# A change to a kernel

A Trainium2 kernel in Tile. Each change is traced through the code before it is run; then its result is given, and at the end why.

## The inputs

From the reference program:

~~~python
D_MODEL = 1024
BATCH = 1
SEQ = 512
DEPTH = 2
DEC_BATCH = 8
DEC_SEQ = 1
PAST_LEN = 1024
PAGE_SIZE = 128
N_AB = (DEPTH + 1) // 2
N_C = DEPTH // 2
D_INNER = 2 * D_MODEL
SSM_HEAD_DIM = 64
SSM_HEADS = D_INNER // SSM_HEAD_DIM
SSM_GROUPS = 4
SSM_STATE = 128
SSM_CONV = 4
SSM_CHUNK = 128
CONV_DIM = D_INNER + 2 * SSM_GROUPS * SSM_STATE
NSA_HEADS = 16
NSA_KV = 2
NSA_HPG = NSA_HEADS // NSA_KV
NSA_HEAD_DIM = 64
CMP_LEN = 32
CMP_STRIDE = 16
CMP_HIDDEN = 128
SLC_LEN = 64
SLC_TOPN = 16
WINDOW = 512
Q_BLOCK = 128
ROPE_THETA = 10000.0
FORCE_SCORE = 1e4
D_CONF = D_MODEL
CONF_CONV = 31
D_FF = 2816
FFN_CONV = 3
EPS = 1e-6
PROJ_SPLITS = (D_INNER, CONV_DIM, SSM_HEADS, NSA_HEADS * NSA_HEAD_DIM,
               2 * NSA_KV * NSA_HEAD_DIM, 2 * NSA_KV * NSA_HEAD_DIM, 2 * NSA_KV * NSA_HEAD_DIM,
               3 * NSA_HEADS)
D_PROJ = sum(PROJ_SPLITS)
D_MIX0 = D_INNER + NSA_HEADS * NSA_HEAD_DIM
kernel_name = 'hybrid_ssd_nsa_conformer_convffn_step'
~~~

The reference program's inputs, by name, type and shape:

~~~text
x_prompt: float32 [1, 512, 1024]
x_sample: float32 [8, 1, 1024]
state_ssm: float32 [1, 8, 32, 64, 128]
state_ssm_conv: float32 [1, 8, 3, 3072]
cache_cmp: float32 [1, 80, 128, 2, 2, 64]
cache_slc: float32 [1, 80, 128, 2, 2, 64]
cache_win: float32 [1, 8, 512, 2, 2, 64]
state_conf_conv: float32 [1, 8, 30, 1024]
state_ffn_conv: float32 [2, 8, 2, 5632]
page_table: int32 [8, 8]
norm_g: float32 [2, 4, 1024]
ab_w_in: float32 [1, 1024, 6992]
ab_conv_w: float32 [1, 4, 3072]
ab_conv_b: float32 [1, 3072]
ab_dt_bias: float32 [1, 32]
ab_a_log: float32 [1, 32]
ab_d_skip: float32 [1, 32]
ab_ssm_norm: float32 [1, 2048]
ab_cmp_pe: float32 [1, 2, 32, 64]
ab_cmp_w1: float32 [1, 2, 2048, 128]
ab_cmp_b1: float32 [1, 2, 128]
ab_cmp_w2: float32 [1, 2, 128, 64]
ab_cmp_b2: float32 [1, 2, 64]
ab_w_out: float32 [1, 3072, 1024]
c_w_pw1: float32 [1, 1024, 2048]
c_b_pw1: float32 [1, 2048]
c_dw_w: float32 [1, 31, 1024]
c_dw_b: float32 [1, 1024]
c_ln_g: float32 [1, 1024]
c_ln_b: float32 [1, 1024]
c_w_pw2: float32 [1, 1024, 1024]
c_b_pw2: float32 [1, 1024]
ffn_w_up: float32 [2, 1024, 5632]
ffn_conv_w: float32 [2, 3, 5632]
ffn_conv_b: float32 [2, 5632]
ffn_w_down: float32 [2, 2816, 1024]
~~~

## The kernel

This version passes the check below. Parts that the changes do not touch are left out, as marked.

~~~python
import math
from contextlib import ExitStack
import numpy as np
import concourse.bass as bass
import concourse.bacc as bacc
import concourse.tile as tile
from concourse import mybir
from concourse._compat import with_exitstack
F32 = mybir.dt.float32
F32R = mybir.dt.float32r
I32 = mybir.dt.int32
AF = mybir.ActivationFunctionType
# ... lines 13 to 15 left out
DRAM = bass.MemoryType.DRAM
D = 1024
KD = 8
S = 512
NB = 8
T = S + NB
PAST = 1024
HALF = ((0, 256), (256, 520))
HEADS = 32
EPS = 1e-6
DFF = 2816
NPAIR = 22
NPHYS = 80
DOWN_GROUPS = ((0, 4), (4, 8), (8, 11), (11, 14), (14, 18), (18, 22))
# ... lines 30 to 35 stand in the diff
def _vec_layout():
    off = 0
    for name, n in (("ng", 64), ("sw", 96), ("sb", 24), ("sn", 16), ("dsk", 16), ("cb1", 2), ("cb2", 2),
                    ("dtb", 1), ("alog", 1), ("bp1", 16), ("dww", 248), ("dwb", 8), ("lng", 8),
                    ("lnb", 8), ("bp2", 8), ("fw", 264), ("fb", 88)):
# ... lines 41 to 53 left out
def _constants():
# ... lines 55 to 62 left out
    sw = np.zeros((128, 128))
# ... lines 64 to 89 left out
def _layout(i):
    A = np.ascontiguousarray
# ... lines 92 to 113 left out
    out["vec"] = A(np.concatenate([v[n] for n in VEC], 1))
    w = i["ab_w_in"][0]
    z0, x0, d0, q0, k0, g0 = 0, 2048, 5120, 5152, 6176, 6944
    zeros = np.zeros((D, 32), w.dtype)
    parts = [w[:, k0:k0 + 768], w[:, q0:q0 + 1024],
             w[:, d0:d0 + 32], zeros, w[:, g0:g0 + 48], zeros[:, :16]]
    for g in range(4):
        parts += [w[:, x0 + 512 * g:x0 + 512 * g + 512], w[:, x0 + 2048 + 128 * g:x0 + 2176 + 128 * g],
# ... lines 122 to 128 stand in the diff
    w = i["c_w_pw1"][0].reshape(KD, 128, 2, 8, 128)
    out["w_pw1"] = A(w.transpose(3, 1, 2, 0, 4)).reshape(8, 128, 2048)
    out["w_pw2"] = A(i["c_w_pw2"][0])
    out["h_sc"] = A(i["state_ssm_conv"][0].reshape(NB, 3, 24, 128).transpose(3, 2, 1, 0)).reshape(128, 24 * 24)
    out["h_cf"] = A(i["state_conf_conv"][0].reshape(NB, 30, 8, 128).transpose(3, 2, 1, 0)).reshape(128, 8 * 240)
    out["h_ff"] = A(i["state_ffn_conv"].reshape(2, NB, 2, 44, 128).transpose(0, 4, 3, 2, 1)).reshape(2, 128, 44 * 16)
    out["st"] = A(i["state_ssm"][0].reshape(NB, 4, 4, 128, 128).transpose(1, 3, 2, 0, 4)).reshape(4, 128, 4096)
    c = i["cache_cmp"][0].reshape(NPHYS, 8, 8, 2, 2, 2, 64)
    out["c_cmp"] = A(c.transpose(0, 3, 6, 4, 5, 2, 1)).reshape(NPHYS * 128, 256)
    c = i["cache_slc"][0].reshape(NPHYS, 128, 2, 128)
# ... lines 139 to 157 left out
def _unpack(o):
    A = np.ascontiguousarray
    y = o["o_y"].reshape(128, KD, T).transpose(2, 1, 0).reshape(T, D)
    yp, ys = A(y[:S])[None], A(y[S:])[:, None]
# ... lines 162 to 180 left out
def step_kernel(ctx: ExitStack, tc: tile.TileContext, I, O, stage=99, dbg=None):
    nc = tc.nc
    cp = ctx.enter_context(tc.tile_pool(name="cp", bufs=1))
    P = {"bk": ctx.enter_context(tc.tile_pool(name="bk", bufs=2)),
         "xp": ctx.enter_context(tc.tile_pool(name="xp", bufs=1))}
    P["raw"] = ctx.enter_context(tc.tile_pool(name="raw", bufs=3, side="right"))
    dp = ctx.enter_context(tc.tile_pool(name="dp", bufs=1, space=DRAM))
# ... lines 188 to 190 left out
    def V(name, j=0):
        o, n = VEC[name]
        return vec[:, o + j:o + j + 1]
# ... lines 194 to 196 left out
    ones = cp.tile([128, 128], F32, name="ones")
# ... lines 198 to 200 left out
    ident, tri = cst0[:, 0:128], cst0[:, 128:256]
    epsT = cp.tile([128, 1], F32, name="epsT")
    nc.vector.memset(epsT, EPS)
    def split(hi, lo, src):
        nc.scalar.activation(hi, src, AF.Copy)
        nc.vector.tensor_sub(lo, src, hi.bitcast(F32))
    def wload(src, n, name, tag):
        res = []
        for j in range(n):
            raw = P["raw"].tile([128, 1024], F32, tag="raw", name="raw_" + name)
            nc.sync.dma_start(raw, src[:, j * 1024:j * 1024 + 1024])
            pool = P["w" + tag]
            hi = pool.tile([128, 1024], F32R, tag="h", name="wh_" + name)
            lo = pool.tile([128, 1024], F32R, tag="l", name="wl_" + name)
            split(hi, lo, raw)
            res.append((hi, lo))
        return res
    def mm3(ps, w, wc, xh, xl, first, last):
        hi, lo = w
        nc.tensor.matmul(ps, hi[:, wc], xh, start=first, stop=False)
        nc.tensor.matmul(ps, hi[:, wc], xl, start=False, stop=False)
        nc.tensor.matmul(ps, lo[:, wc], xh, start=False, stop=last)
    def dense(ps, w, x, hf, c0, c1):
        xh, xl = x[hf]
        cs = slice(c0 - X0[hf], c1 - X0[hf])
        for k in range(KD):
            mm3(ps, w, slice(k * 128, k * 128 + 128), xh[:, k, cs], xl[:, k, cs], k == 0, k == KD - 1)
    def sumsq(wk, ps, src, ks):
# ... lines 229 to 248 stand in the diff
            nc.vector.scalar_tensor_tensor(xf[:, :c1 - c0], src(k), V("ng", (l * 4 + i) * 8 + k), r,
                                           op0=ALU.mult, op1=ALU.mult)
            split(xh[:, k], xl[:, k], xf[:, :c1 - c0])
    def hrows(hf):
        return lambda k: h[:, k, X0[hf]:HALF[hf][1]]
# ... lines 254 to 261 stand in the diff
                                           op0=ALU.mult, op1=ALU.mult)
            nc.vector.tensor_add(h[:, k, c0:c1], h[:, k, c0:c1], t[:, :c1 - c0])
    def acc_half(psp, ws, rhs, f, first, bias=None):
        for m in range(KD):
            ps = psp(f.shape[2])
            for j, (w, (xh, xl)) in enumerate(zip(ws, rhs)):
                mm3(ps, w, slice(m * 128, m * 128 + 128), xh, xl, j == 0, j == len(ws) - 1)
            if not first:
                nc.vector.tensor_add(f[:, m], ps, f[:, m])
            elif bias is None:
                nc.scalar.activation(f[:, m], ps, AF.Copy)
            else:
                nc.scalar.activation(f[:, m], ps, AF.Identity, bias=bias(m))
    def new_x(name, hf):
        n = HALF[hf][1] - X0[hf]
        return tuple(P["xp"].tile([128, KD, n], F32R, tag="x%d%s" % (hf, p), name="x%d%s%s" % (hf, p, name))
                     for p in "hl")
    def new_acc(hf):
        n = HALF[hf][1] - HALF[hf][0]
        return P["fa"].tile([128, KD, n], F32, tag="facc%d" % hf, name="facc%d" % hf)
    def dn(n):
        return P["fp"].tile([128, 512], F32, tag="dn", name="dn", bufs=3)[:, :n]
    def ns(n):
        return P["fp"].tile([128, 512], F32, tag="ns", name="ns", bufs=1)[:, :n]
    def ffn(l, x, after):
        fu = P["fp"]
        facc = {}
        with tc.tile_pool(name="fk%d" % l, bufs=2) as fk:
# ... lines 290 to 339 left out
            last = len(DOWN_GROUPS) - 1
            for gi, (m0, m1) in enumerate(DOWN_GROUPS):
# ... lines 342 to 351 left out
                wd = [wload(I["w_down"][l, m * 128:m * 128 + 128, :], 1, "dn", "d")[0] for m in range(m0, m1)]
                if gi == last:
                    wu = [up(m) for m in range(*skew)]
                for hf in range(2):
                    if gi == last:
                        for m in range(*skew):
                            g[m] = pair(m, (hf,), wu[m - skew[0]], g.get(m))
                    down(wd, [g[m] for m in range(m0, m1)], hf, gi == 0)
# ... lines 360 to 375 stand in the diff
        bk = P["bk"]
        with tc.tile_pool(name="ck", bufs=2) as ck:
            hp = ck.tile([128, 8, NB], F32, name="chp", bufs=1)
            dw = VV("dww").rearrange("p (j m) -> p j m", j=31)
            nc.gpsimd.dma_start(O["o_ch"], I["h_cf"])
            for n in range(2):
                hist = ck.tile([128, 4, 30, NB], F32, tag="chist", name="chist", bufs=1)
                nc.gpsimd.dma_start(hist.rearrange("p a b c -> p (a b c)"), I["h_cf"][:, n * 960:n * 960 + 960])
                nc.gpsimd.tensor_mul(hist, hist, dw[:, 0:30, 4 * n:4 * n + 4].rearrange("p j m -> p m j")[:, :, :, None]
                                     .to_broadcast([128, 4, 30, NB]))
# ... lines 386 to 391 left out
            cv = ck.tile([128, KD, T], F32, name="cv", bufs=1)
            glu = {}
            def gated(m, hfs, ws):
                if m not in glu:
                    glu[m] = ck.tile([128, 30 + T], F32, tag="glu", name="glu", bufs=NGLU)
                    nc.gpsimd.memset(glu[m][:, 0:30], 0.0)
                for s in range(2):
                    ps = fu.tile([128, 1024], F32, tag="up", name="pw1", bufs=2)
                    for hf in hfs:
                        c0, c1 = HALF[hf]
                        dense(ps[:, 256 + c0:256 + c1], ws[s], x, hf, c0, c1)
                    r0, r1 = HALF[hfs[0]][0], HALF[hfs[-1]][1]
                    u = ps[:, 256 + r0:256 + r1]
                    if s == 0:
                        pa = u
                    else:
                        g = glu[m][:, 30 + r0:30 + r1]
                        nc.scalar.activation(g, u, AF.Sigmoid, bias=V("bp1", 8 + m))
                        nc.vector.scalar_tensor_tensor(g, pa, V("bp1", m), g, op0=ALU.add, op1=ALU.mult)
            def conv(m):
# ... lines 412 to 418 left out
                for d in range(taps):
                    n = (30 - d) * 8 + m
                    dh = ck.tile([128, 128], F32R, tag="dh", name="dh", bufs=3)
# ... lines 422 to 450 left out
            for hf, (c0, c1) in enumerate(HALF):
                n = c1 - c0
                y[hf] = new_x("c", hf)
                ps = ns(n)
                for k in range(KD):
                    nc.tensor.matmul(ps, ones, cv[:, k, c0:c1], start=k == 0, stop=k == KD - 1)
                nmu = bk.tile([128, 266], F32, tag="lnv", name="nmu", bufs=1)[:, :n]
                nc.scalar.activation(nmu, ps, AF.Copy, scale=-1.0 / D)
# ... lines 459 to 466 stand in the diff
                    t2 = bk.tile([128, 266], F32, tag="sq", name="sl", bufs=2)[:, :n]
                    nc.scalar.activation(t2, t, AF.Silu, bias=V("lnb", k), scale=V("lng", k))
                    split(y[hf][0][:, k, 0:n], y[hf][1][:, k, 0:n], t2)
            ws = [wload(I["w_pw2"][k * 128:k * 128 + 128, :], 1, "pw2", "u" if k < 4 else "d")[0] for k in range(8)]
            for hf, (c0, c1) in enumerate(HALF):
                f = new_acc(hf)
# ... lines 473 to 479 stand in the diff
            return mp.tile([128, 512], F32, tag="acc", name="acc", bufs=2)[:, :n]
# ... lines 481 to 494 stand in the diff
        ax = ExitStack()
        ap = ax.enter_context(tc.tile_pool(name="ma", bufs=1))
        KH = [ap.tile([128, 1184], F32R, name="KH%d" % g) for g in range(2)]
        KL = [ap.tile([128, 1184], F32R, name="KL%d" % g) for g in range(2)]
        VB = ap.tile([128, 2, 4, 2, 128], F32R, name="VB")
        VC = ap.tile([32, 2, 128], F32R, name="VC")
        vcS = ap.tile([64, NB, 128], F32, name="vcS")
        vnew = ap.tile([64, 128], F32, name="vnew")
        PT = ap.tile([128, 13, 128], F32, name="PT")
        pnT = ap.tile([64, 128], F32, name="pnT")
        idx = ap.tile([128, 64], I32, name="idx")
        p1 = ExitStack()
        tp = p1.enter_context(tc.tile_pool(name="mt", bufs=2))
        x = []
        for hf in range(2):
# ... lines 510 to 535 left out
        for hf in range(2):
            prenorm(P["bk"], lambda n: gen(n, "ns"), hf, lambda k: x[hf][:, k, 0:HALF[hf][1] - X0[hf]], 0, 0, x_in)
        def gather(dst, src, n):
# ... lines 539 to 546 left out
        def dense_rope(mt, name, scale):
            raw = tp.tile([128, T], F32, tag="raw", name=name)
            dst = tp.tile([128, T], F32, tag="rot", name=name + "r")
            for ps, c0, c1 in dense2(mt, name):
                n = c1 - c0
                nc.scalar.activation(raw[:, c0:c1], ps, AF.Copy, scale=scale)
                sw = gen(n, "swap")
# ... lines 554 to 565 left out
        def kv_tile(mt):
# ... lines 567 to 574 left out
            if mt < 2:
                for g in range(2):
                    src = kt[g * 64:g * 64 + 64, 0:S].rearrange("p (c j r) -> p r j c", c=32, j=8)
# ... lines 578 to 600 left out
        bias = tp.tile([128, 2], F32, name="cbias", bufs=1)
# ... lines 602 to 640 left out
        def compress(b):
# ... lines 642 to 644 left out
            cv = ccb.rearrange("p n (v g j c) -> p v j g n c", v=2, g=2, j=8)
            for kv in range(2):
# ... lines 647 to 660 left out
                if kv == 0:
                    nc.tensor.matmul(ps, w2[:, 0:128], hid.rearrange("p g c -> p (g c)"), start=True, stop=True)
                    for g in range(2):
                        sl = slice(g * 64, g * 64 + 64)
                        nc.scalar.activation(kcS[sl, b], ps[sl, g * 64:g * 64 + 64], AF.Identity,
                                             bias=V("cb2", 0)[sl], scale=0.5)
# ... lines 667 to 678 left out
        for ps, c0, c1 in dense2(14, "dtg"):
            nc.scalar.activation(dtg[:, c0:c1], ps, AF.Copy)
        gt = tp.tile([128, 5, 48], F32, name="gt", bufs=1)
        ps = gen(512, "gatesT").rearrange("p (b r) -> p b r", r=64)
# ... lines 683 to 695 left out
        nc.sync.dma_start(hist.rearrange("p a b c -> p (a b c)"), I["h_sc"])
        nc.gpsimd.dma_start(O["o_sh"], I["h_sc"])
        swv = VV("sw").rearrange("p (j m) -> p j m", j=4)
        nc.gpsimd.tensor_mul(hist, hist, swv[:, 0:3, :].rearrange("p j m -> p m j")[:, :, :, None]
                             .to_broadcast([128, 24, 3, NB]))
        nc.vector.tensor_reduce(hp, hist.rearrange("p m j b -> p m b j"), axis=AX.X, op=ALU.add)
        stg = ap.tile([128, 24, 11], F32, name="sstg", bufs=1)
# ... lines 703 to 716 stand in the diff
                                                   op0=ALU.mult, op1=ALU.add)
                nc.vector.tensor_add(c[:, S:T], c[:, S:T], hp[:, m])
                u = c
# ... lines 720 to 732 stand in the diff
        rows = av[:, 0]
        nc.vector.tensor_scalar(v, dtg[0:32], V("dtb")[0:32], None, op0=ALU.add)
        nc.scalar.activation(e, v, AF.Abs)
        nc.scalar.activation(e, e, AF.Exp, scale=-1.0)
        nc.vector.tensor_scalar_add(t, e, 2.0)
# ... lines 738 to 740 left out
        nc.vector.tensor_scalar(t, z, 1.0 / 17, 1.0 / 15, op0=ALU.mult, op1=ALU.add)
# ... lines 742 to 750 left out
        nc.vector.tensor_scalar(e, t, aneg, None, op0=ALU.mult)
        nc.vector.tensor_scalar_mul(z, t, 0.25)
        for c in range(4):
            sl = slice(c * 128, c * 128 + 128)
            nc.vector.tensor_tensor_scan(rows[:, sl], ones[0:32], e[:, sl], 0.0, op0=ALU.mult, op1=ALU.add)
        nc.vector.tensor_copy(rows[:, S:T], e[:, S:T])
        nc.vector.tensor_copy(rows[:, T:528], z[:, S:T])
        nc.sync.dma_start(d_rows, rows)
        ps = gen(256, "rowsT").rearrange("p (a c h) -> p a c h", a=2, c=4)
# ... lines 760 to 766 stand in the diff
        p1.close()
        bp = ExitStack()
        tp = bp.enter_context(tc.tile_pool(name="mb", bufs=2))
        identr = tp.tile([128, 128], F32R, name="identr", bufs=1)
        nc.vector.tensor_copy(identr, ident)
        om, nm_ = CST["maskc"]
        masks = tp.tile([128, 384], F32R, name="masks", bufs=1)
        nc.gpsimd.dma_start(masks, I["cst"][:, om:om + 384])
        maskc, maskd = masks[:, 0:128], masks[:, 128:384]
        def attention(hg):
# ... lines 777 to 779 left out
            for b in range(4):
                nw = 128 * (b + 1)
                QS = tp.tile([128, 4, 128], F32R, tag="QS", name="QS")
                for par in range(2):
                    sl, ot = slice(par * 64, par * 64 + 64), slice(64 - par * 64, 128 - par * 64)
                    src = qh[sl, :, b * 128:b * 128 + 128]
# ... lines 786 to 789 left out
                def scores():
                    return mp.tile([128, 512], F32, tag="sc", name="sc", bufs=3)
# ... lines 792 to 796 left out
                sc = scores()
# ... lines 798 to 811 left out
                mx = tp.tile([128, 3, 4, 2], F32, tag="mx", name="mx", bufs=2)
                Ps = []
                for hh in range(4):
                    if b < 2:
                        sc = scores()
# ... lines 817 to 827 left out
                    else:
                        sv = []
                        for r in range(2):
                            sc = scores()[:, 0:nw]
                            product(sc, hh, 640 * r, 640 * r + nw)
                            nc.tensor.matmul(sc[:, nw - 128:nw], identr, maskd[:, 0:128], start=False, stop=True)
                            nc.vector.tensor_reduce(mx[:, 0, hh, r:r + 1], sc, axis=AX.X, op=ALU.max)
                            nc.vector.tensor_scalar_mul(mx[:, 0, hh, r:r + 1], mx[:, 0, hh, r:r + 1], -1.0)
                            sv.append(sc)
                    pt = tp.tile([128, 2, 512], F32, tag="pt", name="pt", bufs=5)
                    for r in range(2):
                        nc.scalar.activation(pt[:, r, 0:nw], sv[r], AF.Exp, bias=mx[:, 0, hh, r:r + 1],
                                             accum_out=mx[:, 1, hh, r:r + 1])
                    Ps.append(pt)
                nc.vector.reciprocal(mx[:, 2], mx[:, 1])
# ... lines 843 to 850 stand in the diff
                        blocks.append(([p[:, r, n * 128:n * 128 + 128] for p in Ps], 128, VB[:, 1 - r, n, g]))
                po = gen(512, "po")
                for n, (ps4, kn, vb) in enumerate(blocks):
                    pT = gen(512, "pT")
                    for hh in range(4):
                        nc.tensor.transpose(pT[0:kn, hh * 128:hh * 128 + 128], ps4[hh], ident)
                    th = tp.tile([128, 512], F32R, tag="pth", name="pth", bufs=2)
# ... lines 858 to 864 stand in the diff
                for par in range(2):
                    a = po[0:64].rearrange("p (j r k) -> p r j k", j=2, r=2)[:, par]
# ... lines 867 to 933 stand in the diff
                zt = tp.tile([128, T], F32, tag="zt", name="zt", bufs=2)
# ... lines 935 to 941 stand in the diff
                nc.scalar.activation(dec, cl, AF.Exp)
# ... lines 943 to 949 stand in the diff
                for c in range(4):
                    nc.tensor.transpose(ps[:, c * 128:c * 128 + 128], xs[:, c * 128:c * 128 + 128], ident)
                pv = ps.rearrange("p (c h d) -> p c h d", h=2, d=64)
                nc.vector.tensor_mul(xdt, pv, dtT[:, :, hh2][:, :, :, None].to_broadcast([128, 4, 2, 64]))
                nc.vector.tensor_mul(xde, pv, te[:, :, :, None].to_broadcast([128, 4, 2, 64]))
                hst = tp.tile([128, 4, 128], F32, tag="hst", name="hst", bufs=2)
                ps = gen(512, "states")
                for c in range(4):
                    nc.tensor.matmul(ps[:, c * 128:c * 128 + 128], BT[:, c], xde[:, c].rearrange("p h d -> p (h d)"),
                                     start=True, stop=True)
                nc.scalar.activation(hst.rearrange("p c k -> p (c k)"), ps, AF.Copy)
                for c in range(1, 4):
                    for r in range(2):
                        ks = slice(r * 64, r * 64 + 64)
# ... lines 964 to 982 stand in the diff
                nc.vector.scalar_tensor_tensor(y[:, t, 0:S], xs[:, 0:S], V("dsk", 4 * g + t), pd,
                                               op0=ALU.mult, op1=ALU.add)
                tt = tp.tile([128, 384], F32, tag="yt", name="yt", bufs=2)
# ... lines 986 to 1024 stand in the diff
        qa = T1([128, NB, 16], "qa")
        nc.vector.memset(qa, 0.0)
        for g in range(2):
            for r in range(2):
                dst = qa[g * 64:g * 64 + 64].rearrange("p b (g j r) -> p g r j b", g=2, r=2)[:, g, r]
                nc.vector.tensor_copy(dst, qs[r * 64:r * 64 + 64, 4 * g:4 * g + 4])
        sc = [mp.tile([128, 512], F32, tag="sc", name="scS", bufs=3) for _ in range(3)]
        s_c = gen(80, "s_c")
# ... lines 1033 to 1055 left out
        mx = T1([128, 3], "mxs")
# ... lines 1057 to 1067 left out
        ps = gen(128, "pcT")
        nc.tensor.transpose(ps[0:64], pc, ident)
        nc.vector.tensor_copy(pcT, ps[0:64])
        ps = gen(17, "imp")
# ... lines 1072 to 1074 left out
        ps = gen(17, "impg")
# ... lines 1076 to 1111 left out
        ps = gen(256, "pT0")
        nc.tensor.transpose(ps[0:64, 0:128], pc, ident)
        nc.tensor.transpose(ps[0:64, 128:256], pnd.rearrange("p a b -> p (a b)"), ident)
        nc.vector.tensor_copy(PT[0:64, 12], ps[0:64, 0:128])
        nc.vector.tensor_copy(pnT, ps[0:64, 128:256])
        for n in range(3):
            ps = gen(512, "pTs")
            for k in range(4):
                o = (n * 4 + k) * 128
                nc.tensor.transpose(ps[:, k * 128:k * 128 + 128], pk[:, o:o + 128], ident)
            nc.scalar.activation(PT[:, 4 * n:4 * n + 4].rearrange("p a b -> p (a b)"), ps, AF.Copy)
# ... lines 1123 to 1132 stand in the diff
                    for pg in range(4):
                        gather(vt[:, pg], I["c_sv"], b * 8 + n * 4 + pg)
# ... lines 1135 to 1174 stand in the diff
        x, after = boundary("c", 1, 1, 1, 2)
        conformer(x2, after)
        _, after = boundary("d", 1, 3)
        ffn(1, x, after)
    else:
        nc.sync.dma_start(O["o_y"], h.rearrange("p a b -> p (a b)"))
_ARGS = ["x_prompt", "x_sample", "state_ssm", "state_ssm_conv", "cache_cmp", "cache_slc", "cache_win",
         "state_conf_conv", "state_ffn_conv", "page_table", "norm_g", "ab_w_in", "ab_conv_w", "ab_conv_b",
         "ab_dt_bias", "ab_a_log", "ab_d_skip", "ab_ssm_norm", "ab_cmp_pe", "ab_cmp_w1", "ab_cmp_b1",
         "ab_cmp_w2", "ab_cmp_b2", "ab_w_out", "c_w_pw1", "c_b_pw1", "c_dw_w", "c_dw_b", "c_ln_g", "c_ln_b",
         "c_w_pw2", "c_b_pw2", "ffn_w_up", "ffn_conv_w", "ffn_conv_b", "ffn_w_down"]
def kernel(**inputs):
# ... lines 1187 to 1189 left out
    I = {n: nc.dram_tensor("in_" + n, a.shape, mybir.dt.from_np(a.dtype), kind="ExternalInput").ap()
# ... lines 1191 to 1196 left out
~~~

## The check

Each version is built for the chip and then run in the instruction-level simulator with its race detector on. The run must end, and the outputs must be finite and agree with the reference within bounds. A version can fail by a data race, a semaphore race, a deadlock, NaN or inf, wrong values, a read of memory that it has not written, or a refusal by the build. The simulator fills memory that was never written with NaN and refuses most reads of bytes that still belong to an earlier tile. Tile gives a tile its slot at its first write; tiles of one tag take their slots in the order in which the code first writes them, while other ready work may be reordered; a deadlock over slots is found when the kernel is built.

## Change 1, to the kernel above

~~~diff
--- before.py
+++ after.py
@@ -30,6 +30,12 @@
 X0 = (0, 254)
 NEG = -1e30
 XZ0 = 14
+YB = 2
+DCB = 3
+WDM = 3
+HOLD = 4
+OS0 = 1
+ACT_NORM = (0, 1, 2, 3)
 PE_TAPS = (10, 8, 8, 8, 8, 10, 14, 18)
 NGLU = 3
 VEC = {}
@@ -122,7 +128,8 @@
                   w[:, x0 + 2560 + 128 * g:x0 + 2688 + 128 * g], w[:, z0 + 512 * g:z0 + 512 * g + 512]]
     w = np.concatenate(parts, 1)
     out["w_in"] = A(w.reshape(KD, 128, 55, 128).transpose(2, 1, 0, 3)).reshape(55, 128, 1024)
-    out["w_out"] = A(i["ab_w_out"][0])
+    w = i["ab_w_out"][0].reshape(3, KD, 128, 8, 128)
+    out["w_out"] = A(w.transpose(0, 3, 2, 1, 4)).reshape(3, 8, 128, 1024)
     w = i["ffn_w_up"].reshape(2, KD, 128, 2, NPAIR, 128)
     out["w_up"] = A(w.transpose(0, 4, 2, 3, 1, 5)).reshape(2, NPAIR, 128, 2048)
     out["w_down"] = A(i["ffn_w_down"])
@@ -229,20 +236,27 @@
         n = ps.shape[-1]
         for k in ks:
             sq = wk.tile([128, 266], F32, tag="sq", name="sq", bufs=2)
-            nc.scalar.activation(sq[:, :n], src(k), AF.Square)
+            last = nc.scalar.activation(sq[:, :n], src(k), AF.Square)
             nc.tensor.matmul(ps, ones, sq[:, :n], start=(k == ks[0]), stop=(k == ks[-1]))
-    def rstd(wk, ps, scale, name):
+        return last
+    def table(last):
+        with tc.issue_after(last.ins):
+            return nc.scalar.preload_act_table_set("natural_log_exp_and_others")
+    def rstd(wk, ps, scale, name, last=None):
         n = ps.shape[-1]
+        if last is not None:
+            last = table(last)
         l = wk.tile([128, 266], F32, tag="lnv", name="lnv", bufs=1)
-        nc.scalar.activation(l[:, :n], ps, AF.Ln, bias=epsT, scale=scale)
         r = wk.tile([128, 266], F32, tag="rs", name=name, bufs=2)
-        nc.scalar.activation(r[:, :n], l[:, :n], AF.Exp, scale=-0.5)
+        with tc.issue_after(last.ins) if last is not None else ExitStack():
+            nc.scalar.activation(l[:, :n], ps, AF.Ln, bias=epsT, scale=scale)
+            nc.scalar.activation(r[:, :n], l[:, :n], AF.Exp, scale=-0.5)
         return r[:, :n]
     def prenorm(wk, psp, hf, src, l, i, x):
         c0, c1 = X0[hf], HALF[hf][1]
         ps = psp(c1 - c0)
-        sumsq(wk, ps, src, range(KD))
-        r = rstd(wk, ps, 1.0 / D, "rs1")
+        last = sumsq(wk, ps, src, range(KD))
+        r = rstd(wk, ps, 1.0 / D, "rs1", last)
         xh, xl = x[hf]
         for k in range(KD):
             xf = wk.tile([128, 266], F32, tag="xf", name="xf", bufs=3)
@@ -254,8 +268,8 @@
     def postnorm(wk, psp, hf, f, l, i):
         c0, c1 = HALF[hf]
         ps = psp(c1 - c0)
-        sumsq(wk, ps, lambda k: f[:, k], range(KD))
-        r = rstd(wk, ps, 1.0 / D, "rs2")
+        last = sumsq(wk, ps, lambda k: f[:, k], range(KD))
+        r = rstd(wk, ps, 1.0 / D, "rs2", last)
         for k in range(KD):
             t = wk.tile([128, 266], F32, tag="xf", name="xf", bufs=3)
             nc.vector.scalar_tensor_tensor(t[:, :c1 - c0], f[:, k], V("ng", (l * 4 + i) * 8 + k), r,
@@ -360,16 +374,16 @@
                     if gi == last:
                         after(hf, facc[hf])
             nc.gpsimd.dma_start(O["o_ff"][l], stg.rearrange("p a b -> p (a b)"))
-    def boundary(name, l, i, l2=None, i2=None):
+    def boundary(name, l, i, l2=None, i2=None, psp=ns):
         x = {}
         def after(hf, f):
-            postnorm(P["bk"], ns, hf, f, l, i)
+            postnorm(P["bk"], psp, hf, f, l, i)
             if l2 is None:
                 c0, c1 = HALF[hf]
                 nc.sync.dma_start(O["o_y"].rearrange("p (k t) -> p k t", k=KD)[:, :, c0:c1], h[:, :, c0:c1])
             else:
                 x[hf] = new_x(name, hf)
-                prenorm(P["bk"], ns, hf, hrows(hf), l2, i2, x)
+                prenorm(P["bk"], psp, hf, hrows(hf), l2, i2, x)
         return x, after
     def conformer(x, after):
         fu = P["fp"]
@@ -459,8 +473,8 @@
                 for k in range(KD):
                     nc.vector.tensor_add(cv[:, k, c0:c1], cv[:, k, c0:c1], nmu)
                 ps = ns(n)
-                sumsq(bk, ps, lambda k: cv[:, k, c0:c1], range(KD))
-                r = rstd(bk, ps, 1.0 / D, "rsl")
+                last = sumsq(bk, ps, lambda k: cv[:, k, c0:c1], range(KD))
+                r = rstd(bk, ps, 1.0 / D, "rsl", last)
                 for k in range(KD):
                     t = bk.tile([128, 266], F32, tag="xf", name="xn", bufs=3)[:, :n]
                     nc.vector.tensor_mul(t, cv[:, k, c0:c1], r)
@@ -473,7 +487,7 @@
                 acc_half(dn, ws, [(y[hf][0][:, k, 0:c1 - c0], y[hf][1][:, k, 0:c1 - c0]) for k in range(8)], f, True,
                          bias=lambda m: V("bp2", m))
                 after(hf, f)
-    def mixer():
+    def mixer(begin):
         mp = P["mp"]
         x_in = {hf: new_x("m", hf) for hf in range(2)}
         def acc(n):
@@ -481,14 +495,14 @@
         def gen(n=512, name="gen"):
             return mp.tile([128, 512], F32, tag="g", name=name, bufs=3)[:, :n]
         mc = ctx.enter_context(tc.tile_pool(name="mc", bufs=1))
-        colc = mc.tile([128, 4, 32], F32, name="colc")
+        ncol = mc.tile([128, 4, 32], F32, name="ncol")
         dtT = mc.tile([128, 4, 32], F32, name="dtT")
         gTc = mc.tile([128, 4, 16], F32, name="gTc")
         gTsw = mc.tile([128, 4, 16, 2], F32, name="gTsw")
         gS = mc.tile([128, 3], F32, name="gS")
         d_rows = dp.tile([32, 528], F32, name="d_rows")
         d_gs = dp.tile([8, 48], F32, name="d_gs")
-        d_bc = dp.tile([8, 8, 128], F32, name="d_bc")
+        d_bc = dp.tile([8, 4, 128], F32, name="d_bc")
         d_q = [dp.tile([128, 2, S], F32, name="d_q%d" % n) for n in range(4)]
         d_yn = [dp.tile([128, 2, T], F32, name="d_yn%d" % n) for n in range(4)]
         spill = [dp.tile([128, T], F32, name="spill%d" % n) for n in range(40)]
@@ -703,14 +717,16 @@
         def xz_tile(g, t):
             mt = 15 + 10 * g + t
             u = ap.tile([128, T], F32, tag="u", name="u", bufs=2)
+            m = 4 * g + t if t < 4 else (16 + g if t == 4 else 20 + g)
+            if t < 6:
+                c = ap.tile([128, T], F32, tag="uc", name="uc", bufs=1)
             for ps, c0, c1 in dense2(mt, "xz"):
                 nc.scalar.activation(u[:, c0:c1], ps, AF.Copy)
+                if t < 6:
+                    nc.scalar.activation(c[:, c0:c1], ps, AF.Identity, bias=V("sb", m), scale=V("sw", 3 * 24 + m))
             th = ap.tile([128, T], F32, tag="uth", name="uth", bufs=2)
             if t < 6:
-                m = 4 * g + t if t < 4 else (16 + g if t == 4 else 20 + g)
                 nc.gpsimd.tensor_copy(stg[:, m], u[:, 509:520])
-                c = ap.tile([128, T], F32, tag="uc", name="uc", bufs=1)
-                nc.vector.tensor_scalar(c, u, V("sw", 3 * 24 + m), V("sb", m), op0=ALU.mult, op1=ALU.add)
                 for j in (2, 1, 0):
                     d = 3 - j
                     nc.vector.scalar_tensor_tensor(c[:, d:S], u[:, 0:S - d], V("sw", j * 24 + m), c[:, d:S],
@@ -720,13 +736,12 @@
             nc.scalar.activation(th, u, AF.Tanh, scale=0.5)
             nc.vector.scalar_tensor_tensor(th, th, 1.0, u, op0=ALU.add, op1=ALU.mult)
             nc.sync.dma_start(spill[g * 10 + t], th)
-            if t in (4, 5):
-                k = g + 4 * (t - 4)
+            if t == 4:
                 ps = acc(128)
                 nc.tensor.transpose(ps[0:8], th[:, S:T], ident)
                 r = ap.tile([8, 128], F32, tag="bst", name="bst", bufs=1)
                 nc.vector.tensor_copy(r, ps[0:8])
-                nc.sync.dma_start(d_bc[:, k], r)
+                nc.sync.dma_start(d_bc[:, g], r)
         nsa_sample(mp, gen, C, tp, knew, qs, kcS, PT, pnT, gS, gather)
         av = tp.tile([32, 4, 528], F32, tag="big", name="av")
         v, e, z, t = (av[:, n, 0:T] for n in range(4))
@@ -760,7 +775,7 @@
         for c in range(4):
             nc.tensor.transpose(ps[:, 0, c], rows[:, c * 128:c * 128 + 128], ident[0:32, 0:32])
             nc.tensor.transpose(ps[:, 1, c], z[:, c * 128:c * 128 + 128], ident[0:32, 0:32])
-        nc.vector.tensor_copy(colc, ps[:, 0])
+        nc.vector.tensor_scalar_mul(ncol, ps[:, 0], -1.0)
         nc.vector.tensor_copy(dtT, ps[:, 1])
         for n in range(XZ0):
             xz_tile(n // 10, n % 10)
@@ -843,8 +858,11 @@
                 nc.vector.tensor_mul(mx[:, 2], mx[:, 2], gTsw[:, b, 4 * hg:4 * hg + 4])
                 for hh in range(4):
                     for r in range(2):
-                        nc.vector.tensor_scalar(Ps[hh][:, r, 0:nw], Ps[hh][:, r, 0:nw], mx[:, 2, hh, r:r + 1], None,
-                                                op0=ALU.mult)
+                        p = Ps[hh][:, r, 0:nw]
+                        if r == 0 and b in ACT_NORM:
+                            nc.scalar.activation(p, p, AF.Copy, scale=mx[:, 2, hh, r:r + 1])
+                        else:
+                            nc.vector.tensor_scalar(p, p, mx[:, 2, hh, r:r + 1], None, op0=ALU.mult)
                 blocks = [([pc[:, hh] for hh in range(4)], 32, VC[:, g])]
                 for n in range(b + 1):
                     for r in range(2):
@@ -858,7 +876,7 @@
                     tl = tp.tile([128, 512], F32R, tag="ptl", name="ptl", bufs=2)
                     split(th[0:kn], tl[0:kn], pT[0:kn])
                     nc.tensor.matmul(po, vb, th[0:kn], start=n == 0, stop=False)
-                    nc.tensor.matmul(po, vb, tl[0:kn], start=False, stop=n == len(blocks) - 1)
+                    last = nc.tensor.matmul(po, vb, tl[0:kn], start=False, stop=n == len(blocks) - 1)
                 tmp = tp.tile([64, 512], F32, tag="otmp", name="otmp", bufs=1)
                 nc.scalar.activation(tmp, po[64:128], AF.Copy)
                 yo = tp.tile([128, 2, 128], F32, tag="yo", name="yo")
@@ -867,67 +885,83 @@
                     bb = tmp.rearrange("p (j r k) -> p r j k", j=2, r=2)[:, par]
                     nc.vector.tensor_add(yo[par * 64:par * 64 + 64], a, bb)
                 nc.sync.dma_start(d_yn[hg][:, :, b * 128:b * 128 + 128], yo)
+                if OS0 <= 4 * hg + b < OS0 + NB:
+                    with tc.issue_after(last.ins):
+                        sample(4 * hg + b - OS0)
+        sample, sample_end = nsa_sample_out(gen, tp, PT, pnT, vcS, vnew, gather, d_yn)
         for hg in range(4):
             attention(hg)
             for n in range(XZ0 + (40 - XZ0) * hg // 4, XZ0 + (40 - XZ0) * (hg + 1) // 4):
                 xz_tile(n // 10, n % 10)
-            if hg == 0:
-                nsa_sample_out(gen, tp, PT, pnT, vcS, vnew, gather, d_yn)
+        sample_end()
         nc.sync.dma_start(O["o_sc"], stg.rearrange("p a b -> p (a b)"))
         bp.close()
         ax.close()
         P["fa"] = ctx.enter_context(tc.tile_pool(name="fa", bufs=1))
         facc = [new_acc(hf) for hf in range(2)]
         sp_ = ExitStack()
-        P["wd"] = sp_.enter_context(tc.tile_pool(name="wdm", bufs=4))
+        wdx = ExitStack()
         tp = sp_.enter_context(tc.tile_pool(name="ms", bufs=1))
-        def wout(k0):
-            return [wload(I["w_out"][k * 128:k * 128 + 128, :], 1, "wo", "d")[0] for k in range(k0, k0 + 4)]
+        def gen2(n=512, name="gen2"):
+            return mp.tile([128, 512], F32, tag="sc", name=name, bufs=3)[:, :n]
+        def out_block(kg, x, m, hf, w, first):
+            c0, c1 = HALF[hf]
+            ps = acc(c1 - c0)
+            dense(ps, w, x, hf, c0, c1)
+            if first:
+                nc.scalar.activation(facc[hf][:, m], ps, AF.Copy)
+            else:
+                nc.vector.tensor_add(facc[hf][:, m], ps, facc[hf][:, m])
+        def wout(kg, m, tag="u"):
+            return wload(I["w_out"][kg, m], 1, "wo", tag)[0]
+        def own(hf):
+            return slice(HALF[hf][0] - X0[hf], HALF[hf][1] - X0[hf])
         sn4 = tp.tile([128, 16], F32, name="sn4")
         nc.vector.tensor_scalar_mul(sn4, VV("sn"), 0.25)
         def nsa_out():
-            yy = [new_x("n", hf) for hf in range(2)]
+            yy = {hf: new_x("n", hf) for hf in range(2)}
             for k in range(8):
                 yt = tp.tile([128, T], F32, tag="zt", name="ynl", bufs=2)
                 nc.sync.dma_start(yt, d_yn[k // 2][:, k % 2])
                 for hf, (c0, c1) in enumerate(HALF):
-                    split(yy[hf][0][:, k, 0:c1 - c0], yy[hf][1][:, k, 0:c1 - c0], yt[:, c0:c1])
-            for n in range(2):
-                ks = range(4 * n, 4 * n + 4)
-                ws = wout(16 + 4 * n)
-                for hf, (c0, c1) in enumerate(HALF):
-                    acc_half(acc, ws, [(yy[hf][0][:, k, 0:c1 - c0], yy[hf][1][:, k, 0:c1 - c0]) for k in ks],
-                             facc[hf], n == 0)
-        def scan_group(g):
+                    split(yy[hf][0][:, k, own(hf)], yy[hf][1][:, k, own(hf)], yt[:, c0:c1])
+            def part(m):
+                w = wout(2, m)
+                for hf in range(2):
+                    out_block(2, yy, m, hf, w, True)
+            return part
+        def scan_group(g, beside):
             hs = slice(g * 8, g * 8 + 8)
-            Bm = tp.tile([128, T], F32, tag="Bm", name="Bm", bufs=1)
-            Cm = tp.tile([128, T], F32, tag="Cm", name="Cm", bufs=1)
+            Bm = tp.tile([128, T], F32, tag="Bm", name="Bm", bufs=2)
+            Cm = tp.tile([128, T], F32, tag="Cm", name="Cm", bufs=2)
             nc.sync.dma_start(Bm, spill[g * 10 + 4])
             nc.sync.dma_start(Cm, spill[g * 10 + 5])
-            Bb = tp.tile([128, 2, NB, 128], F32, tag="Bb", name="Bb", bufs=1)
-            for k in range(2):
-                for b in range(NB):
-                    nc.sync.dma_start(Bb[:, k, b], d_bc[b, 4 * k + g:4 * k + g + 1, :].to_broadcast([128, 128]))
-            BT = tp.tile([128, 4, 128], F32, tag="BT", name="BT", bufs=1)
+            Bb = tp.tile([128, NB, 128], F32, tag="Bb", name="Bb", bufs=2)
+            nc.sync.dma_start(Bb, d_bc[:, g:g + 1, :].rearrange("b o n -> o b n").to_broadcast([128, NB, 128]))
+            bcs = tp.tile([128, 2, NB], F32, tag="bcs", name="bcs", bufs=2)
+            nc.vector.tensor_mul(bcs[:, 0], Bm[:, S:T], Cm[:, S:T])
+            ps = gen2(NB, "bcs")
+            nc.tensor.matmul(ps, ones, bcs[:, 0], start=True, stop=True)
+            nc.vector.tensor_copy(bcs[:, 1], ps)
+            BT = tp.tile([128, 4, 128], F32, tag="BT", name="BT", bufs=2)
             ps = gen(512, "BT")
             for c in range(4):
                 nc.tensor.transpose(ps[:, c * 128:c * 128 + 128], Bm[:, c * 128:c * 128 + 128], ident)
             nc.scalar.activation(BT.rearrange("p c n -> p (c n)"), ps, AF.Copy)
-            cbm = tp.tile([128, 4, 128], F32, tag="cbm", name="cbm", bufs=1)
+            cbm = tp.tile([128, 4, 128], F32, tag="cbm", name="cbm", bufs=2)
             ps = gen(512, "cb")
             for c in range(4):
                 cs = slice(c * 128, c * 128 + 128)
                 nc.tensor.matmul(ps[:, cs], Bm[:, cs], Cm[:, cs], start=True, stop=True)
             nc.vector.tensor_mul(cbm, ps.rearrange("p (c i) -> p c i", c=4), tri[:, None, :].to_broadcast([128, 4, 128]))
-            y = P["xp"].tile([128, 4, T], F32, tag="x0l", name="y")
+            y = tp.tile([128, 4, T], F32, tag="y", name="y", bufs=YB)
             for t in range(4):
                 hh2 = slice(g * 8 + 2 * t, g * 8 + 2 * t + 2)
                 xs = tp.tile([128, T], F32, tag="xs", name="xs", bufs=2)
                 nc.sync.dma_start(xs, spill[g * 10 + t])
                 cum = tp.tile([128, 2, 528], F32, tag="cum", name="cum", bufs=2)
-                for r in range(2):
-                    k = g * 8 + 2 * t + r
-                    nc.sync.dma_start(cum[:, r], d_rows[k:k + 1, :].to_broadcast([128, 528]))
+                k = g * 8 + 2 * t
+                nc.sync.dma_start(cum, d_rows[k:k + 2, :].rearrange("(o h) t -> o h t", o=1).to_broadcast([128, 2, 528]))
                 st0 = tp.tile([128, NB, 128], F32, tag="st0", name="st0", bufs=3)
                 stv = I["st"][g].rearrange("p (t f) -> p t f", t=4)
                 nc.sync.dma_start(st0.rearrange("p b c -> p (b c)"), stv[:, t])
@@ -935,7 +969,7 @@
                 nc.sync.dma_start(zt, spill[g * 10 + 6 + t])
                 cl = cum[:, :, 0:S].rearrange("p h (c k) -> p c h k", k=128)[:, :, :, 127]
                 te = tp.tile([128, 4, 2], F32, tag="te", name="te", bufs=2)
-                nc.vector.tensor_sub(te, cl, colc[:, :, hh2])
+                nc.vector.tensor_add(te, cl, ncol[:, :, hh2])
                 nc.scalar.activation(te, te, AF.Exp)
                 nc.vector.tensor_mul(te, te, dtT[:, :, hh2])
                 dec = tp.tile([128, 4, 2], F32, tag="dec", name="dec", bufs=2)
@@ -943,7 +977,7 @@
                 E = tp.tile([128, T], F32, tag="E", name="E", bufs=2)
                 for r in range(2):
                     sl = slice(r * 64, r * 64 + 64)
-                    nc.scalar.activation(E[sl], cum[sl, r, 0:T], AF.Exp)
+                    nc.scalar.activation(E[sl, 128:T], cum[sl, r, 128:T], AF.Exp)
                 xdt = tp.tile([128, 4, 2, 64], F32, tag="xdt", name="xdt", bufs=2)
                 xde = tp.tile([128, 4, 2, 64], F32, tag="xde", name="xde", bufs=2)
                 ps = gen(512, "xT")
@@ -964,19 +998,17 @@
                         nc.vector.scalar_tensor_tensor(hst[:, c, ks], hst[:, c - 1, ks], dec[:, c, r:r + 1],
                                                        hst[:, c, ks], op0=ALU.mult, op1=ALU.add)
                 nc.sync.dma_start(O["o_sp"][g][:, t * 128:t * 128 + 128], hst[:, 3])
-                pd = gen(512, "yd")
+                pd = gen2(512, "yd")
                 for r in range(2):
-                    dc = tp.tile([128, 4, 128], F32, tag="dc", name="dc", bufs=3)
+                    dc = tp.tile([128, 4, 128], F32, tag="dc", name="dc", bufs=DCB)
                     for c in range(4):
-                        nc.vector.tensor_scalar(dc[:, c], cum[:, r, c * 128:c * 128 + 128],
-                                                colc[:, c, g * 8 + 2 * t + r:g * 8 + 2 * t + r + 1], 0.0,
-                                                op0=ALU.subtract, op1=ALU.min)
-                    nc.scalar.activation(dc, dc, AF.Exp)
-                    nc.vector.tensor_mul(dc, dc, cbm)
+                        nc.scalar.activation(dc[:, c], cum[:, r, c * 128:c * 128 + 128], AF.Exp,
+                                             bias=ncol[:, c, k + r:k + r + 1])
+                    nc.vector.scalar_tensor_tensor(dc, dc, 1.0, cbm, op0=ALU.min, op1=ALU.mult)
                     for c in range(4):
                         nc.tensor.matmul(pd[r * 64:r * 64 + 64, c * 128:c * 128 + 128], xdt[:, c, r], dc[:, c],
                                          start=True, stop=True)
-                po = gen(512, "yo")
+                po = gen2(512, "yo")
                 for c in range(1, 4):
                     cs = slice(c * 128, c * 128 + 128)
                     nc.tensor.matmul(po[:, cs], hst[:, c - 1], Cm[:, cs], start=True, stop=True)
@@ -986,39 +1018,75 @@
                 nc.vector.tensor_mul(tt, po[:, 128:512], E[:, 128:512])
                 nc.gpsimd.tensor_add(y[:, t, 128:S], y[:, t, 128:S], tt)
                 dtx = tp.tile([128, NB], F32, tag="dtx", name="dtx", bufs=2)
-                ys = tp.tile([128, NB], F32, tag="ys", name="ys", bufs=2)
+                ys = tp.tile([128, 2, NB], F32, tag="ys", name="ys", bufs=2)
                 for r in range(2):
                     sl = slice(r * 64, r * 64 + 64)
                     nc.vector.tensor_mul(dtx[sl], xs[sl, S:T], cum[sl, r, T:528])
+                hT = tp.tile([128, NB, 128], F32, tag="hT", name="hT", bufs=1)
+                for n in range(2):
+                    ps = gen2(512, "hT")
+                    for b in range(4):
+                        nc.tensor.transpose(ps[:, b * 128:b * 128 + 128], st0[:, 4 * n + b], ident)
+                    nc.scalar.activation(hT[:, 4 * n:4 * n + 4].rearrange("p b k -> p (b k)"), ps, AF.Copy)
+                ps = gen(NB, "hC")
                 for b in range(NB):
-                    tb = tp.tile([128, 128], F32, tag="tb", name="tb", bufs=2)
-                    nc.scalar.activation(tb, Bb[:, 0, b], AF.Copy, scale=dtx[:, b:b + 1])
+                    nc.tensor.matmul(ps[:, b:b + 1], hT[:, b], Cm[:, S + b:S + b + 1], start=True, stop=True)
+                nc.vector.tensor_mul(ys[:, 0], ps, E[:, S:T])
+                nc.vector.tensor_mul(ys[:, 1], dtx, bcs[:, 1])
+                nc.vector.tensor_add(ys[:, 0], ys[:, 0], ys[:, 1])
+                for b in range(NB):
+                    tb = tp.tile([128, 128], F32, tag="tb", name="tb", bufs=3)
+                    nc.scalar.activation(tb, Bb[:, b], AF.Copy, scale=dtx[:, b:b + 1])
                     nc.vector.scalar_tensor_tensor(st0[:, b], st0[:, b], E[:, S + b:S + b + 1], tb,
                                                    op0=ALU.mult, op1=ALU.add)
-                    tj = tp.tile([128, 128], F32, tag="tj", name="tj", bufs=2)
-                    nc.vector.scalar_tensor_tensor(tj, st0[:, b], 1.0, Bb[:, 1, b], op0=ALU.mult, op1=ALU.mult,
-                                                   accum_out=ys[:, b:b + 1])
                 nc.sync.dma_start(O["o_ss"][g].rearrange("p (t f) -> p t f", t=4)[:, t],
                                   st0.rearrange("p b c -> p (b c)"))
-                nc.vector.scalar_tensor_tensor(y[:, t, S:T], xs[:, S:T], V("dsk", 4 * g + t), ys,
+                nc.vector.scalar_tensor_tensor(y[:, t, S:T], xs[:, S:T], V("dsk", 4 * g + t), ys[:, 0],
                                                op0=ALU.mult, op1=ALU.add)
                 nc.vector.tensor_mul(y[:, t], y[:, t], zt)
-            ws = wout(4 * g)
+                beside(t)
+            ys_[g] = y
+        ys_ = {}
+        def gated(g, yx):
+            y = ys_.pop(g)
             for hf, (c0, c1) in enumerate(HALF):
-                ghl = P["xp"].tile([128, 2, 4, c1 - c0], F32R, tag="x%dh" % hf, name="ghl")
                 ps = gen(c1 - c0, "yn")
-                sumsq(P["bk"], ps, lambda k: y[:, k, c0:c1], range(4))
-                r = rstd(P["bk"], ps, 1.0 / (512 * 16), "rsg")
+                last = sumsq(P["bk"], ps, lambda k: y[:, k, c0:c1], range(4))
+                r = rstd(P["bk"], ps, 1.0 / (512 * 16), "rsg", last if g == 0 and hf == 0 else None)
                 for t in range(4):
                     nc.vector.scalar_tensor_tensor(y[:, t, c0:c1], y[:, t, c0:c1], sn4[:, 4 * g + t:4 * g + t + 1], r,
                                                    op0=ALU.mult, op1=ALU.mult)
-                    split(ghl[:, 0, t], ghl[:, 1, t], y[:, t, c0:c1])
-                acc_half(acc, ws, [(ghl[:, 0, t], ghl[:, 1, t]) for t in range(4)], facc[hf], False)
-        nsa_out()
-        for g in range(4):
-            scan_group(g)
+                    split(yx[hf][0][:, 4 * (g % 2) + t, own(hf)], yx[hf][1][:, 4 * (g % 2) + t, own(hf)],
+                          y[:, t, c0:c1])
+        part = nsa_out()
+        for kg in range(2):
+            for g in (2 * kg, 2 * kg + 1):
+                def beside(t):
+                    if g % 2 == 0:
+                        part(2 * t)
+                        part(2 * t + 1)
+                scan_group(g, beside)
+                if g % 2 == 0:
+                    yx = {hf: new_x("s", hf) for hf in range(2)}
+                gated(g, yx)
+            if kg == 0:
+                def part(m, yx=yx):
+                    w = wout(0, m)
+                    for hf in range(2):
+                        out_block(0, yx, m, hf, w, False)
         sp_.close()
-        return facc
+        P["wd"] = wdx.enter_context(tc.tile_pool(name="wdm", bufs=WDM, side="right"))
+        after = begin(lambda n: gen(n, "ns"))
+        for m in range(HOLD, 8):
+            w = wout(1, m)
+            for hf in range(2):
+                out_block(1, yx, m, hf, w, False)
+        ws = [wout(1, m, "d" if m < WDM else "u") for m in range(HOLD)]
+        for hf in range(2):
+            for m in range(HOLD):
+                out_block(1, yx, m, hf, ws[m], False)
+            after(hf, facc[hf])
+        wdx.close()
     def nsa_sample(mp, gen, C, tp, knew, qs, kcS, PT, pnT, gS, gather):
         def T1(shape, name):
             return tp.tile(shape, F32, name=name, bufs=1)
@@ -1123,10 +1191,10 @@
     def nsa_sample_out(gen, tp, PT, pnT, vcS, vnew, gather, d_yn):
         ys = tp.tile([128, KD, NB], F32, name="ysS", bufs=1)
         oT = tp.tile([128, NB, 16], F32, name="oT", bufs=1)
-        for b in range(NB):
-            ps = gen(128, "osum")[0:16]
+        def step(b):
+            ps = gen(16, "osum")
             bs = slice(b * 16, b * 16 + 16)
-            nc.tensor.matmul(ps, PT[0:63, 12, bs], vcS[0:63, b], start=True, stop=False)
+            nc.tensor.matmul(ps, vcS[0:63, b], PT[0:63, 12, bs], start=True, stop=False)
             for n in range(3):
                 vt = tp.tile([128, 4, 128], F32, tag="vt", name="vt", bufs=3)
                 if n < 2:
@@ -1135,40 +1203,40 @@
                 else:
                     nc.sync.dma_start(vt.rearrange("p a b -> p (a b)"), I["c_wv"][b])
                 for k in range(4):
-                    nc.tensor.matmul(ps, PT[:, 4 * n + k, bs], vt[:, k], start=False, stop=False)
-            nc.tensor.matmul(ps, pnT[:, bs], vnew, start=False, stop=True)
-            ob = tp.tile([16, 128], F32, tag="ob", name="ob")
-            nc.scalar.activation(ob, ps, AF.Copy)
-            ps = gen(16, "obT")
-            nc.tensor.transpose(ps, ob, ident[0:16, 0:16])
+                    nc.tensor.matmul(ps, vt[:, k], PT[:, 4 * n + k, bs], start=False, stop=False)
+            nc.tensor.matmul(ps, vnew, pnT[:, bs], start=False, stop=True)
             nc.vector.tensor_copy(oT[:, b], ps)
-        pv = oT.rearrange("p b (g j r) -> p g r j b", g=2, r=2)
-        for g in range(2):
-            for r in range(2):
-                nc.vector.tensor_copy(ys[r * 64:r * 64 + 64, 4 * g:4 * g + 4], pv[g * 64:g * 64 + 64, g, r])
-        for n in range(4):
-            nc.sync.dma_start(d_yn[n][:, :, S:T], ys[:, 2 * n:2 * n + 2])
+        def end():
+            pv = oT.rearrange("p b (g j r) -> p g r j b", g=2, r=2)
+            for g in range(2):
+                for r in range(2):
+                    nc.vector.tensor_copy(ys[r * 64:r * 64 + 64, 4 * g:4 * g + 4], pv[g * 64:g * 64 + 64, g, r])
+            for n in range(4):
+                nc.sync.dma_start(d_yn[n][:, :, S:T], ys[:, 2 * n:2 * n + 2])
+        return step, end
+    x = {}
+    def begin(psp):
+        nonlocal h, x
+        h = ctx.enter_context(tc.tile_pool(name="hpool", bufs=1)).tile([128, KD, T], F32, name="h")
+        for c0, c1 in HALF:
+            nc.sync.dma_start(h[:, :, c0:c1], I["x"][:, :, c0:c1])
+        x, after = boundary("a", 0, 1, 0, 2, psp)
+        return after
     if stage != 1:
         with tc.tile_pool(name="wum", bufs=3, side="right") as P["wu"], \
                 tc.tile_pool(name="mp", bufs=1, space=PSUM) as P["mp"]:
-            facc = mixer()
+            mixer(begin)
     else:
         nc.scalar.dma_start(vec[:, 64:], I["vec"][:, 64:])
         P["fa"] = ctx.enter_context(tc.tile_pool(name="fa", bufs=1))
+        begin(None)
     P["fp"] = ctx.enter_context(tc.tile_pool(name="fp", bufs=1, space=PSUM))
     P["wu"] = ctx.enter_context(tc.tile_pool(name="wuf", bufs=4, side="right"))
     P["wd"] = ctx.enter_context(tc.tile_pool(name="wdf", bufs=5))
-    hpool = ctx.enter_context(tc.tile_pool(name="hpool", bufs=1))
-    h = hpool.tile([128, KD, T], F32, name="h")
-    for c0, c1 in HALF:
-        nc.sync.dma_start(h[:, :, c0:c1], I["x"][:, :, c0:c1])
-    x, after = boundary("a", 0, 1, 0, 2)
-    for hf in range(2):
-        if stage == 1:
+    if stage == 1:
+        for hf in range(2):
             x[hf] = new_x("a", hf)
             prenorm(P["bk"], ns, hf, hrows(hf), 0, 2, x)
-        else:
-            after(hf, facc[hf])
     if stage != 3:
         x2, after = boundary("b", 0, 3, 1, 0)
         ffn(0, x, after)
~~~

### Trace

1. The hunks in order.
- Constants YB=2, DCB=3, WDM=3, HOLD=4, OS0=1, ACT_NORM.
- `w_out` becomes [3,8,128,1024], indexed (kg, m, p, k·128+c).
- `sumsq` returns its last Square; `table` preloads a set; `rstd` is issued after it; `boundary` takes `psp`.
- `colc` becomes `ncol` (negated); `d_bc` shrinks to [8,4,128], B rows only.
- `xz_tile`: tap 3 plus bias is written to `c` by ScalarE from PSUM.
- Attention: r=0 normalisation on ScalarE; `sample(b)` runs inside the loop.
- `gen2` uses PSUM tag "sc"; `out_block` calls `dense`; `own(hf)` slices.
- `scan_group`: `bcs`, single broadcast DMAs, `E` from column 128, `dc` by Exp then min, sample output through `hT`.
- `gated`, `beside`, the tail with pool `wdm`; swapped matmul operands in `step`; `begin` creates `h`.

2. Does the `w_out` layout suit `dense`? Row index is kg·1024+k·128+p. `transpose(0,3,2,1,4)` gives (kg,m,p,k,c), so `w[:, k*128:k*128+128]` is lhsT [p,c] for chunk k. kg=2 holds rows 2048–3071, the old `wout(16..23)`. For kg=0, group g tile t is old k=4g+t, stored at `4*(g%2)+t`: g=1,t=3 gives 7; g=3,t=3 gives kg=1, slot 7, row chunk 15. The mapping holds.

3. Are the x columns read by `dense` written? `cs = slice(c0 - X0[hf], c1 - X0[hf])` is 0:256 for hf=0 and 2:266 for hf=1; `own(hf)` is the same slice. Columns 0:2 of half 1 stay unwritten, and `dense` never reads them.

4. Tags "x0h" etc., pool `xp` bufs=1. Order: `yy`; `scan_group(0)` with part(0..7) over t=0..3; then `gated(0)` first writes `yx`, waiting on yy's readers, all earlier in program order. kg=1: `scan_group(2)` runs the new `part` on the old `yx` (bound by `yx=yx`; `beside` looks `part` up at call time), then `gated(2)` writes the next. In `after(0)`, `new_x("a",0)` follows all eight hf=0 blocks: m=4..7 first, m=0..3 just before. Half 1 uses separate tags. No slot cycle arises here.

5. Accumulator start: `out_block(2,…,True)` copies into `facc[hf][:, m]` for m=0..7 during g=0; kg=0 and kg=1 add. Every column block gets one copy and two adds.

6. Weight slots. `wum` bufs=3, `wdm` bufs=3. `ws`: m=0,1,2 take tag pool "d" (3 live of 3), m=3 takes "u" (1 live of 3) after m=4..7 have rotated. The four held tiles fit.

7. PSUM slots. Banks: acc 2 + g 3 + sc 3 = 8, unchanged. Per t, tag "sc": `pd`, `po`, `hT`0, `hT`1. The fourth waits until one of these three is released; `pd` is released by `scalar_tensor_tensor(y[:, t, 0:S], …, pd)`, which reads `xs`, `dsk` and `pd` and writes into `y`. `y` has 2 slots and `gated(g)` frees one before g+2. In attention, `sample` takes one "g" tile after `po` and `pT` are consumed. Widths are at most 512.

8. `step(b)`: 4·hg+b in 1..8 gives samples 0..7, so all of `oT` is written before `sample_end()`. Out = lhsT.T@rhs: `vcS[0:63,b]` [63,128] against [63,16] gives [128,16], the transpose of the old product, which is what `oT[:, b]` held. `vnew` [64,128] with `pnT[:, bs]` [64,16] agrees. One group, `start=True` first, in a tile of its own; the Trainium skill, page "PSUM — Partial Sum Buffer", says a `first_mm` clears the bits of its own bank, on the quadrants it writes.

9. `xz_tile`: `c = sw3·ps + sb`, the same as before, for the column ranges `dense2` yields, which also fill all of `u`. Two ScalarE reads of one bank are on one engine. `d_bc[:, g]` is written at t=4 for g=0..3, and `Bb` reads those rows.

10. Sample output. New state = E·h0 + dtx·B, so y = E·(h0·C) + dtx·(B·C). `hT[:, b]` is [state, p]; the matmul with `Cm[:, S+b]` gives [p,1]. `bcs[:,1]` is the partition sum of B·C by `ones`. The transposes read `st0` before the in-place update in program order, and Tile tracks that WAR. `E` is read at 128:512 and S:T only, inside the written 128:T. The eight single-column groups never accumulate. The one-column width legality rests on builder checks not printed. `k` in the `dc` bias is `g*8+2*t`, with no reassignment in the printed lines; t=3,g=3,r=1 gives head 31.

11. Can the Exp without the earlier clamp overflow? Old: `min(cum - colc, 0)` then Exp. New: `activation(dc[:, c], cum[...], AF.Exp, bias=ncol…)` gives exp(cum_i − cum_j) for all partitions j and columns i of a chunk. `rows` is a per-chunk running sum of `e = t·aneg`, decreasing, so for i<j the argument is positive, up to 127·dt·|A|. fp32 overflows past about 88.7, that is a mean dt·|A| above 0.70. The values of `ab_a_log` and `ab_dt_bias` are not printed; the original clamp suggests large arguments occur, so `dc` may hold +inf briefly.

12. Does that inf reach an output? The next instruction is `scalar_tensor_tensor(dc, dc, 1.0, cbm, op0=ALU.min, op1=ALU.mult)`: min(inf,1)=1, then times `cbm`, finite and masked by `tri`. exp(min(a,0)) = min(exp(a),1), so values match the old path and inf·0 never forms. The Trainium skill, page "ScalarE: Activation LUTs", describes clamping of out-of-range inputs and special results, so a finite argument gives no NaN. The exposure is only the intermediate written to `dc` and read by VectorE, should the check flag inf on the way.

13. Activation tables. `gated` preloads only for g=0,hf=0. The same page warns a missing function gives wrong results silently, and states a compiler pass places a load before each activation needing one; the preload is an addition to that. `issue_after` adds only same-engine order edges to an earlier instruction: for `sample`, TensorE matmuls after `last`, which does not depend on them.

14. `h` and pools. `nonlocal h` needs a binding in `step_kernel`; the removed lines held one, and lines 188–190 and 194–196 are left out, so this is not decidable. `begin` loads both halves of `h` before `after`; `prenorm(1)` reads columns 254:520 after `postnorm` of both halves. `hpool` opens after `sp_.close()` on the left; `wdm` on the right closes before `wum`. SBUF growth in `ms`: `y` 2×8320, `hT` 4096, doubled Bm/Cm/BT/cbm about 8256, against the 32 KiB `wdm` no longer open there. The total cannot be formed.

15. Weighing. Indices, slots and written ranges close on printed lines. The riskiest new access is the unclamped Exp into `dc`, closed for the outputs by the `ALU.min` line; it fails only if transient inf both occurs and is flagged. Build-side uncertainties (space, `h` binding, one-column matmuls) rank below it. The forecast is a pass, with NaN/inf on the way as the chief alternative.

Verdict before the run: it passes the check (chance of passing: 57 in 100).

### Result

The version produced NaN or inf.

~~~text
NonfiniteError: dt.float32@cum_9566_set+528:[[1056, 128], [1, 128]]_acted has 1342 nonfinite elements, 8.19091796875%
~~~

## Trying a fix

Step 11 found this fault. The name `cum_9566_set+528` with `[1056, 128], [1, 128]` is `cum[:, 1, 0:128]`, and `_acted` marks its Exp output: 1342 of 16384 elements, 8.19 percent, are nonfinite. The repair must bound the argument by 0 before `AF.Exp`.

~~~diff
--- before.py
+++ after.py
@@ -1003,6 +1003,7 @@
                     dc = tp.tile([128, 4, 128], F32, tag="dc", name="dc", bufs=DCB)
                     for c in range(4):
-                        nc.scalar.activation(dc[:, c], cum[:, r, c * 128:c * 128 + 128], AF.Exp,
-                                             bias=ncol[:, c, k + r:k + r + 1])
+                        nc.vector.tensor_scalar(dc[:, c], cum[:, r, c * 128:c * 128 + 128],
+                                                ncol[:, c, k + r:k + r + 1], 0.0, op0=ALU.add, op1=ALU.min)
+                    nc.scalar.activation(dc, dc, AF.Exp)
                     nc.vector.scalar_tensor_tensor(dc, dc, 1.0, cbm, op0=ALU.min, op1=ALU.mult)
                     for c in range(4):
~~~

Adding `ncol` and taking the minimum with 0 bounds every Exp argument from above, so no result overflows. The `te`, `dec` and `E` exponentials already take non-positive arguments. No tile or slot is added, and the in-place Exp on `dc` is the form of the version before. The later minimum with 1.0 stays harmless. The build has passed, so the main risk is a fault in the sample output or the tail that the stop at this Exp hid. Chance of passing: 88 in 100.

The patched version passed the check.

The run confirms that bounding the argument by 0 before `AF.Exp` removes the overflow; the patched version was not run on a chip. The patch only quiets the check: exp(min(a, 0)) equals min(exp(a), 1), so the multiply by `cbm` gets the same values in both versions, and the one thing removed is the inf that `dc` held before the `ALU.min`. It gives up the subtraction folded into ScalarE's `bias`, which returns to VectorE, and keeps `ncol` and the fused minimum and multiply. That `te`, `dec` and `E` take non-positive arguments rests on the sign of `aneg`, set in left-out lines.

## Why change 1 failed

The deciding rule comes from the message: a nonfinite activation result stops the run at that instruction, before `op0=ALU.min, op1=ALU.mult` executes. The kernel before the change was protected by `op0=ALU.subtract, op1=ALU.min` ahead of the Exp.

On a chip likely only the checker objects: the code takes min with 1.0 before the multiply, so an inf becomes 1. The Trainium skill, page "ScalarE: Activation LUTs", says out-of-range inputs are clamped.

The trace in hindsight. Steps 11 and 12 found the right line and the right arithmetic: "`dc` may hold +inf briefly". The error is in the weighing. Step 12 left open "should the check flag inf on the way", and step 15 ranked it below a pass with "it fails only if transient inf both occurs and is flagged". Step 11 had itself judged large arguments probable, so the forecast of a pass rested on the unsupported assumption that the check would let a transient inf through.

The check lists "NaN or inf" as a failure without restricting it to outputs, so the later `ALU.min` could not close the risk. The removed clamp before `AF.Exp` showed that positive arguments were guarded against, and the step's own threshold, a mean dt·|A| of 0.70 over 127 positions, is low. The input values are not printed, so the trace could not decide whether the overflow occurs; the message shows that it does.

To carry over. When a change moves a clamp from before an Exp to after it, bound the unclamped argument over the masked entries too; if it can pass about 88.7, expect the check to stop at the activation, whatever a later min does to the inf.
